# A change to a kernel

A Trainium2 kernel in raw Bass for eight cores. Each change is traced through the code before it is run; then its result is given, and at the end why.

## The inputs

From the reference program:

~~~python
D_MODEL = 1024
BATCH = 16
SEQ = 2048
DEPTH = 4
N_MIXERS = 3
D_FF = 4 * D_MODEL
N_GROUPS = 4
GROUP_DIM = D_MODEL // N_GROUPS
POOL_WINDOWS = (2, 4, 8, 16)
CONV_WIDTH = 31
CONV_PAD = CONV_WIDTH // 2
D_CONV = D_MODEL
NORM_EPS = 1e-6
LN_EPS = 1e-5
RES_SCALE = (2 * DEPTH) ** -0.5
kernel_name = 'hybrid_pool_conv_fourier_encoder'
def setup_inputs(seed: int = 0) -> dict:
    key = jax.random.key(seed)
    keys = iter(jax.random.split(key, 64))
    f32 = jnp.float32
    def dense(shape, fan_in, scale=1.0):
        return jax.random.normal(next(keys), shape, f32) * (scale * fan_in ** -0.5)
    def gain(n):
        return 1.0 + 0.02 * jax.random.normal(next(keys), (n,), f32)
    def bias(n):
        return 0.02 * jax.random.normal(next(keys), (n,), f32)
    inp = {'x': jax.random.normal(next(keys), (BATCH, SEQ, D_MODEL), f32)}
    def mlp_params(i):
        inp[f'l{i}_norm_mlp'] = gain(D_MODEL)
        inp[f'l{i}_mlp_up'] = dense((D_MODEL, D_FF), D_MODEL)
        inp[f'l{i}_mlp_down'] = dense((D_FF, D_MODEL), D_FF, RES_SCALE)
    def pool_params(i):
        inp[f'l{i}_norm_mix'] = gain(D_MODEL)
        inp[f'l{i}_pool_w_in'] = dense((D_MODEL, D_MODEL), D_MODEL)
        inp[f'l{i}_pool_w_group'] = dense((N_GROUPS, GROUP_DIM, GROUP_DIM), GROUP_DIM)
        inp[f'l{i}_pool_scale'] = gain(D_MODEL)
        inp[f'l{i}_pool_w_out'] = dense((D_MODEL, D_MODEL), D_MODEL, RES_SCALE)
        mlp_params(i)
    def conv_params(i):
        inp[f'l{i}_norm_mix'] = gain(D_MODEL)
        inp[f'l{i}_conv_w_in'] = dense((D_MODEL, 2 * D_CONV), D_MODEL)
        inp[f'l{i}_conv_dw'] = dense((CONV_WIDTH, D_CONV), CONV_WIDTH)
        inp[f'l{i}_conv_dw_bias'] = bias(D_CONV)
        inp[f'l{i}_conv_ln_g'] = gain(D_CONV)
        inp[f'l{i}_conv_ln_b'] = bias(D_CONV)
        inp[f'l{i}_conv_w_out'] = dense((D_CONV, D_MODEL), D_CONV, RES_SCALE)
        mlp_params(i)
    def fourier_params(i):
        inp[f'l{i}_norm_mix'] = gain(D_MODEL)
        inp[f'l{i}_fourier_w_in'] = dense((D_MODEL, D_MODEL), D_MODEL)
        inp[f'l{i}_fourier_w_out'] = dense((D_MODEL, D_MODEL), D_MODEL, RES_SCALE)
        mlp_params(i)
    pool_params(0)
    conv_params(1)
    fourier_params(2)
    pool_params(3)
    inp['final_norm'] = gain(D_MODEL)
    return inp
~~~

## The kernel

This version passes the check below. Parts that the changes do not touch are left out, as marked.

~~~python
import math
import numpy as np
import ml_dtypes
import concourse.bass as bass
import concourse.mybir as mybir
from concourse.bass_utils import run_bass_kernel_spmd
F32 = mybir.dt.float32
BF16 = mybir.dt.bfloat16
AF = mybir.ActivationFunctionType
ALU = mybir.AluOpType
POOL_WINDOWS = (2, 4, 8, 16)
CONV_W = 31
CONV_PAD = 15
NORM_EPS = 1e-6
LN_EPS = 1e-5
TT = 512
GRAN = 256
class Cfg:
    def __init__(self, S=2048, D=1024, FF=4096, NSEQ=2, kinds=("pool", "conv", "four", "pool"),
                 layer_ids=None, final=True, SL=512, arena_bytes=220160, dma_scratch=8192):
        self.S, self.D, self.FF, self.NSEQ = S, D, FF, NSEQ
        self.kinds = tuple(kinds)
        self.layer_ids = tuple(layer_ids) if layer_ids is not None else tuple(range(len(kinds)))
        self.final = final
        self.DC = D // 128
        self.GC = self.DC // 4
        self.DG = D // 4
        self.NT = S // TT
        self.TC = S // 128
        self.SL = SL
        self.arena_bytes = arena_bytes
        self.dma_scratch = dma_scratch
        assert D % 512 == 0 and S % TT == 0 and FF % SL == 0 and self.TC % 2 == 0
def vec_layout(cfg):
    lay, off = {}, 0
    def put(name, n):
        nonlocal off
        lay[name] = off
        off += n
    DC = cfg.DC
    for kind, li in zip(cfg.kinds, cfg.layer_ids):
# ... lines 42 to 54 left out
    for kind, li in zip(cfg.kinds, cfg.layer_ids):
# ... lines 56 to 66 left out
def pack_vecs(cfg, inputs):
    lay, nv = vec_layout(cfg)
    DC = cfg.DC
    V = np.zeros((128, nv), np.float32)
    def colmajor(v):
        return np.asarray(v, np.float32).reshape(DC, 128).T
    for name, off in lay.items():
# ... lines 74 to 89 left out
def const_tables(cfg):
# ... lines 91 to 96 left out
    DG, GC, S, TC, NT = cfg.DG, cfg.GC, cfg.S, cfg.TC, cfg.NT
# ... lines 98 to 111 left out
    def trig(f, tt_, kk):
        return f(2.0 * np.pi * ((np.outer(tt_, kk) % S).astype(np.float64)) / S)
# ... lines 114 to 118 left out
    so = trig(np.sin, np.concatenate([t[512:513], t[1:512]]), k1)
    def chunks(x):
        return x.reshape(x.shape[0] // 128, 128, x.shape[1]).transpose(1, 0, 2).reshape(128, -1)
# ... lines 122 to 126 left out
class Prog:
    ENG = ("pe", "act", "dve", "pool", "sp")
    def __init__(self):
        self.ops = {e: [] for e in self.ENG}
        self.lastw = {}
        self.readers = {}
        self.chan_ops = {}
        self.gcache = {}
        self.seq = 0
# ... lines 136 to 145 left out
        off = ap.offset % pstep if pstep > 0 else ap.offset
# ... lines 147 to 163 left out
    def add(self, eng, build, reads=(), writes=(), chan=None, group=None):
        op = Op()
        op.eng, op.build, op.chan, op.group, op.signal = eng, build, chan, group, False
# ... lines 167 to 169 left out
        def dep(d):
            if d is None:
                return
            if d.chan is None and d.eng == "pe" and eng == "pe" and chan is None:
                return
            if chan is not None and d.chan == chan and d.group == group:
                return
            key = ("c", d.chan) if d.chan else ("e", d.eng)
            cur = deps.get(key)
            if cur is None or d.seq > cur.seq:
                deps[key] = d
# ... lines 181 to 238 left out
    def sem_keys(self):
        keys = [("e", e) for e in self.ENG if any(o.chan is None for o in self.ops[e])]
        keys += [("c", ch) for ch in self.chan_ops]
        return keys
    def emit(self, block, sems, final_waits):
        attr = {"pe": "tensor", "act": "scalar", "dve": "vector", "pool": "gpsimd", "sp": "sync"}
        for e in self.ENG:
# ... lines 246 to 248 left out
            def body(eng, ops=ops, e=e):
                for op in ops:
                    for key, val in op.waits:
                        eng.wait_ge(sems[key], val)
                    ins = op.build(eng)
                    if op.chan:
                        ins.then_inc(sems[("c", op.chan)], 16)
                    elif op.signal:
                        ins.then_inc(sems[("e", e)], 1)
                if e == "sp":
                    for key, val in final_waits:
                        eng.wait_ge(sems[key], val)
            getattr(block, attr[e])(body)
def al(x, a=GRAN):
    return (x + a - 1) // a * a
class Rot:
    def __init__(self, items):
        self.items = list(items)
        self.i = 0
    def next(self):
        v = self.items[self.i % len(self.items)]
        self.i += 1
        return v
class Builder:
    def __init__(self, cfg):
        self.cfg = cfg
        self.P = Prog()
        self.nc = bass.Bass("TRN2", target_bir_lowering=False, dynamic_dma_scratch_size=cfg.dma_scratch)
        self.out_final = []
    def mm(self, out, lhsT, rhs, start, stop):
        self.P.add("pe", lambda e: e.matmul(out, lhsT, rhs, start=start, stop=stop),
                   reads=[lhsT, rhs], writes=[out])
    def act(self, out, in_, func, bias=None, scale=None, eng="act"):
        reads = [in_]
        kw = {}
        if bias is not None:
            kw["bias"] = bias
            if not isinstance(bias, (int, float)):
                reads.append(bias)
        if scale is not None:
            kw["scale"] = scale
            if not isinstance(scale, (int, float)):
                reads.append(scale)
        self.P.add(eng, lambda e: e.activation(out, in_, func, **kw), reads=reads, writes=[out])
    def tt(self, out, in0, in1, op, eng="dve"):
        self.P.add(eng, lambda e: e.tensor_tensor(out, in0, in1, op), reads=[in0, in1], writes=[out])
    def ts(self, out, in0, s1, op0, s2=None, op1=None, eng="dve"):
        reads = [in0] + [s for s in (s1, s2) if s is not None and not isinstance(s, (int, float))]
        if op1 is None:
            self.P.add(eng, lambda e: e.tensor_scalar(out, in0, s1, None, op0), reads=reads, writes=[out])
        else:
            self.P.add(eng, lambda e: e.tensor_scalar(out, in0, s1, s2, op0, op1), reads=reads, writes=[out])
    def scan(self, out, in0, in1, init=0.0):
        self.P.add("dve", lambda e: e.tensor_tensor_scan(out, in0, in1, init, ALU.add, ALU.subtract),
                   reads=[in0, in1] + ([] if isinstance(init, float) else [init]), writes=[out])
    def stt(self, out, in0, scalar, in1, op0, op1, eng="dve"):
        reads = [in0, in1] + ([] if isinstance(scalar, (int, float)) else [scalar])
        self.P.add(eng, lambda e: e.scalar_tensor_tensor(out, in0, scalar, in1, op0, op1),
                   reads=reads, writes=[out])
    def copy(self, out, in_, eng="dve"):
        if eng == "act":
            self.act(out, in_, AF.Copy)
        else:
            self.P.add(eng, lambda e: e.tensor_copy(out, in_), reads=[in_], writes=[out])
    def recip(self, out, in_):
        self.P.add("dve", lambda e: e.reciprocal(out, in_), reads=[in_], writes=[out])
    def memset(self, ap, val, eng="dve"):
        self.P.add(eng, lambda e: e.memset(ap, val), writes=[ap])
    def dma(self, q, chan, group, out, in_, **kw):
        return self.P.add(q, lambda e: e.dma_start(out=out, in_=in_, **kw), reads=[in_], writes=[out],
                          chan=chan, group=group)
    def view(self, off, dtype, dims):
        esz = 2 if dtype == BF16 else 4
        n = 1
        for d in dims:
            n *= d
        nb = n * esz
        assert off % 4 == 0 and nb % 4 == 0, (off, nb)
        assert off + nb <= self.cfg.arena_bytes, ("arena overflow", off, nb, self.cfg.arena_bytes)
        ap = self.arena[:, off // 4:(off + nb) // 4]
        if dtype != F32:
            ap = ap.bitcast(dtype)
        if len(dims) == 2:
            ap = ap.rearrange("p (a b) -> p a b", a=dims[0])
        elif len(dims) == 3:
            ap = ap.rearrange("p (a b c) -> p a b c", a=dims[0], b=dims[1])
        return ap
    def slab_plan(self):
        cfg = self.cfg
        D, DC, FF, SL, S = cfg.D, cfg.DC, cfg.FF, cfg.SL, cfg.S
        W = self.wdram
# ... lines 340 to 342 left out
        def rows(ap):
            return ap.rearrange("(kc p) n -> p kc n", p=128)
# ... lines 345 to 376 left out
    def w_issue(self):
        while self.w_issued < len(self.plan) and self.w_free[self.plan[self.w_issued][1]]:
            key, slot, pieces = self.plan[self.w_issued]
            self.w_free[slot] = False
            views = []
            for (off, dims, src) in pieces:
                dst = self.view(self.W_SLOTS[slot] + off, F32 if key[2] == "x" else BF16, dims)
                views.append(dst)
                self.dma("pool", f"w{slot}", key, dst, src)
            self.w_map[key] = (slot, views)
            self.w_issued += 1
    def w_get(self, *key):
        self.w_issue()
        return self.w_map[(self.seq_i,) + key][1]
    def w_release(self, *key):
        slot, _v = self.w_map[(self.seq_i,) + key]
        self.w_free[slot] = True
        self.w_issue()
    def vcol(self, name, c, n=1):
        o = self.vlay[name] + c
        return self.VEC[:, o:o + n]
    class NormState:
        def __init__(self, gname, final=False, seq=0, late=False):
            self.gname, self.final, self.seq, self.late = gname, final, seq, late
            self.pending = []
            self.pooled = set()
            self.xsrc = {}
            self.rsrc = None
            self.deferred = []
            self.done = set()
            self.after = None
            self.dst = {}
            self.pool_tiles = [True] * 4
    def square_sum(self, n, j, c, pooled):
        sl = slice(j * TT, (j + 1) * TT)
        def dst(k):
            if n.late:
                return self.SQT[:, k, :]
            return n.scr[:, k, :] if n.final and j == 3 else self.H[:, k, sl]
# ... lines 416 to 419 left out
        if c == self.cfg.DC - 1:
# ... lines 421 to 427 left out
            n.pending.append(j)
    def pre_chunk(self, n, j, c, pooled=True):
        self.square_sum(n, j, c, pooled)
        if n.late:
            sl = slice(j * TT, (j + 1) * TT)
            self.act(self.H[:, c, sl], self.X[:, c, sl], AF.Copy, scale=self.vcol(n.gname, c))
    def emit_pre(self, n, j):
        for c in range(self.cfg.DC):
            self.pre_chunk(n, j, c, False)
    def flush_stats(self, n):
        cfg = self.cfg
        if not n.pending:
            return
        j = n.pending.pop(0)
        sl = slice(j * TT, (j + 1) * TT)
        bank = self.rotS.next()
        if j in n.pooled:
            self.mm(bank, self.ONES, self.HL[0], True, False)
            self.mm(bank, self.ONES, self.HL[1], False, True)
            self.hl_used = False
        else:
            for c in range(cfg.DC):
                if n.late:
                    sq = self.SQT[:, c, :]
                else:
                    sq = n.scr[:, c, :] if n.final and j == 3 else self.H[:, c, sl]
                self.mm(bank, self.ONES, sq, c == 0, c == cfg.DC - 1)
        r = self.RT[j] if n.late or n.final and j < 3 or n.rsrc and j < 2 else bank
        self.act(r, bank, AF.Ln, bias=self.vcol("eps", 0), scale=1.0 / cfg.D)
        self.act(r, r, AF.Exp, scale=-0.5)
        if n.late:
            n.done.add(j)
            return
        if n.final:
            tail = n.after is None and j == cfg.NT - 1
            o = n.dst[j]
            if j < cfg.NT - 1:
                shape = [128, cfg.DC, TT]
                self.tt(o, self.X[:, :, sl], r.unsqueeze(1).broadcast_to(shape), ALU.mult, eng="pool")
                self.tt(o, o, self.vcol(n.gname, 0, cfg.DC).unsqueeze(2).broadcast_to(shape), ALU.mult, eng="pool")
            for c in range(cfg.DC):
                if j == cfg.NT - 1:
                    self.stt(o[:, c, :], self.X[:, c, sl], self.vcol(n.gname, c), r, ALU.mult, ALU.mult)
                if tail and c % 2 == 1 or not tail and c == cfg.DC - 1:
                    c0 = c - 1 if tail else 0
                    self.out_final.append(self.dma(
                        "sp", f"out{j}", ("o", n.seq, j),
                        self.outT[n.seq][c0 * 128:(c + 1) * 128, sl].rearrange("(c p) t -> p c t", p=128),
                        o[:, c0:c + 1, :]))
            if n.after is not None:
                self.load_x_tile(n.seq + 1, j)
            n.done.add(j)
            return
        def scale(c):
            x = n.xsrc[j][:, c, :] if j in n.xsrc else self.X[:, c, sl]
            self.stt(self.H[:, c, sl], x, self.vcol(n.gname, c), r, ALU.mult, ALU.mult)
            if c == cfg.DC - 1:
                n.done.add(j)
        self.dveq += [(scale, c) for c in range(cfg.DC)]
    def fin_hook(self, six, j, dc):
        n = self.nxt
        a = n.after
        if six and (dc == 3 and j in (1, 2) or dc == 7 and j == 3):
            self.flush_stats(n)
            if a is not None and j == 2:
                a.xsrc[2] = n.dst[0]
                self.dma("sp", "xs", ("xs", n.seq), n.dst[0],
                         self.xT[n.seq + 1][:, 2 * TT:3 * TT].rearrange("(c p) t -> p c t", p=128))
        if a is not None:
            if dc == 7 and six and j >= 2:
                self.emit_pre(a, j - 2)
            if dc == 3 and not six and j >= 2:
                self.flush_stats(a)
                if j == 3:
                    self.emit_pre(a, 2)
        if dc == 7 and not six:
            if j == 3:
                self.dve_pop()
            if j == 3 and a is not None:
                a.xsrc[3] = self.w_map[(n.seq + 1, self.cfg.layer_ids[0], "x")][1][0]
                self.emit_pre(a, 3)
                n.dst[3] = a.xsrc[3]
            self.emit_pre(n, j)
    def dve_pop(self, k=None):
        while self.dveq and k != 0:
            f, c = self.dveq.pop(0)
            f(c)
            k = None if k is None else k - 1
    def flush_post(self, n):
        self.flush_stats(n)
        self.dve_pop()
    def flush_now(self):
        self.flush_post(self.cur)
    def first_w(self, g):
        key, slot, pieces = self.plan[0]
        off, dims, src = pieces[0]
        dst = self.view(self.W_SLOTS[slot] + off, BF16, dims)
        q = dims[1] // 4
        self.dma("pool", f"wf{g}", key, dst[:, :, g * q:(g + 1) * q], src[:, :, g * q:(g + 1) * q])
        self.w_free[slot] = False
        self.w_map[key] = (slot, [dst])
        self.w_issued = 1
    def load_x_tile(self, s, j, q="sp"):
        sl = slice(j * TT, (j + 1) * TT)
        self.dma(q, f"xin{j}{q[0]}", ("x", s, j), self.X[:, :, sl],
                 self.xT[s][:, sl].rearrange("(c p) t -> p c t", p=128))
    def _ready(self, n, j, drain=True):
        if n is None:
            return
        if self.h_free:
            self.flush_stats(n)
            if drain:
                self.dve_pop()
            self.emit_pre(n, j)
        else:
            n.deferred.append(j)
    def x_ready(self, j):
        self._ready(self.nxt, j)
    def drain(self, n):
        if n is None:
            return
        assert self.h_free
        while n.deferred:
            self.flush_post(n)
            self.emit_pre(n, n.deferred.pop(0))
    def need_H(self, j):
        n = self.cur
        while j not in n.done:
            assert self.h_free
            if self.dveq:
                self.dve_pop()
            elif n.pending:
                self.flush_post(n)
            elif n.deferred:
                self.emit_pre(n, n.deferred.pop(0))
            else:
                raise AssertionError(("H tile never produced", j))
    def mlp(self, li, order):
        cfg = self.cfg
        DC, SL, NT = cfg.DC, cfg.SL, cfg.NT
        FCS = SL // 128
        nslab = cfg.FF // SL
        assert nslab >= 2
        flex = self.FLEX
        A = [self.view(flex + i * FCS * TT * 2, BF16, (FCS, TT)) for i in range(2)]
# ... lines 573 to 578 left out
        def up(i):
            s, j = steps[i]
            wu = self.w_get(li, s)[0]
            sl = slice(j * TT, (j + 1) * TT)
            a = A[i % 2]
            if s == 0:
                self.need_H(j)
            for fc in range(FCS):
                bank = self.rotU.next()
                for kc in range(DC):
                    self.mm(bank, wu[:, kc, fc * 128:(fc + 1) * 128], self.H[:, kc, sl], kc == 0, kc == DC - 1)
                t = Tr.next()
                self.stt(t, bank, 0.0, self.RT[j], ALU.max, ALU.mult)
                self.act(a[:, fc, :], t, AF.Square)
                self.dve_pop(1)
        def down(i):
            s, j = steps[i]
            wd = self.w_get(li, s)[1]
            sl = slice(j * TT, (j + 1) * TT)
            a = A[i % 2]
            for dc in range(DC):
                bank = self.rotD.next()
                for fc in range(FCS):
                    self.mm(bank, wd[:, fc, dc * 128:(dc + 1) * 128], a[:, fc, :], fc == 0, fc == FCS - 1)
                self.tt(self.X[:, dc, sl], self.X[:, dc, sl], bank, ALU.add)
                if dc % 2:
                    self.dve_pop(1)
                if s == nslab - 1 and self.nxt is not None and not self.nxt.final:
                    self.pre_chunk(self.nxt, j, dc, self.nxt.pool_tiles[j])
                if self.nxt is not None and self.nxt.final:
                    if s >= last:
                        self.fin_hook(s == last, j, dc)
                elif s == last and dc == 3 and self.nxt is not None:
                    self.flush_stats(self.nxt)
            if (s, j) == steps[i] and (i + 1 == len(steps) or all(t[0] != s for t in steps[i + 1:])):
                self.w_release(li, s)
        up(0)
        for i in range(len(steps)):
            if i + 1 < len(steps):
                up(i + 1)
            if i == 0 and self.cur.deferred:
                n = self.cur
                t = n.deferred.pop()
                self.flush_stats(n)
                for c in range(DC):
                    self.square_sum(n, t, c, True)
            down(i)
    def pool_layer(self, li):
        cfg = self.cfg
        DC, GC, DG, S, NT = cfg.DC, cfg.GC, cfg.DG, cfg.S, cfg.NT
        PL = 16
        L = PL + S + 8
        off = self.FLEX
        NU = 4
# ... lines 633 to 637 left out
        off = self.FLEX_END - L * 4 - DC * DG * 2
        T = self.view(off, F32, (L,))
        WGT = self.view(off, F32, (DC, DG)); off += L * 4
        WGS = self.view(off, BF16, (DC, DG)); off += DC * DG * 2
        CAR = self.CAR
        assert off <= self.FLEX_END and self.FLEX + DC * S * 2 + NU * L * 4 <= self.FLEX_END - L * 4 - DC * DG * 2
        (win,) = self.w_get(li, "in")
        if self.fin is None:
            self.dma("sp", "wgt", (li, self.seq_i), WGT, self.wdram[f"l{li}_pool_w_gt"])
        eo = self.vlay["edges"]
        chunks = [g * GC + oc for g in range(3, -1, -1) for oc in range(GC)]
# ... lines 649 to 651 left out
        def stageA(i, tiles):
            ci = chunks[i]
            u = Ub[i % NU]
            for j in tiles:
                self.need_H(j)
                bank = self.rotA.next()
                for kc in range(DC):
                    self.mm(bank, win[:, kc, ci * 128:(ci + 1) * 128], self.H[:, kc, j * TT:(j + 1) * TT],
                            kc == 0, kc == DC - 1)
                self.act(u[:, PL + j * TT:PL + (j + 1) * TT], bank, AF.Copy)
        N1 = (NT - 1) * TT - 8
        split = (0, 1, 2)
        def stageB(i, part=None):
            ci = chunks[i]
            g = ci // GC
# ... lines 667 to 698 left out
        def compose(g):
            bs = []
            for mc in range(GC):
                for nh in range(2):
                    bank = self.rotA.next()
                    for kd in range(GC):
                        self.mm(bank, WGS[:, g * GC + kd, mc * 128:(mc + 1) * 128],
                                wout[:, g * GC + kd, nh * 512:(nh + 1) * 512], kd == 0, kd == GC - 1)
                    bs.append((mc, nh, bank))
            for mc, nh, bank in bs:
                self.act(wout[:, g * GC + mc, nh * 512:(nh + 1) * 512], bank, AF.Copy)
        first = self.seq_i == 0 and li == cfg.layer_ids[0]
        begun = {}
        def wgs():
            for kc in range(DC):
                self.act(WGS[:, kc, :], WGT[:, kc, :], AF.Copy, scale=self.vcol(f"l{li}_pool_scale", kc))
# ... lines 715 to 771 left out
        ebanks = [self.rotA.next() for _ in range(6)]
# ... lines 773 to 775 left out
        for j in range(NT):
            sl = slice(j * TT, (j + 1) * TT)
            for oc in range(DC):
                if j == 0 and oc < 6:
                    bank = ebanks[oc]
                else:
                    bank = self.rotA.next()
                    for kc in range(DC):
                        self.mm(bank, wout[:, kc, oc * 128:(oc + 1) * 128], Pm[:, kc, sl], kc == 0, kc == DC - 1)
                self.tt(self.X[:, oc, sl], self.X[:, oc, sl], bank, ALU.add)
                if oc == DC - 1:
                    self.flush_stats(self.nxt)
                self.pre_chunk(self.nxt, j, oc)
        self.w_release(li, "out")
    def conv_layer(self, li):
        cfg = self.cfg
        DC, S, NT, D = cfg.DC, cfg.S, cfg.NT, cfg.D
        P8, NQ = 8, 5
        NG, TAU = D // 16, S // P8
        VW = TAU + 4
        base = self.H_OFF
        vp0 = base + DC * S * 2
        for i in range(NG // 2):
            assert base + (i + 1) * 2 * TAU * 4 <= vp0 + (2 * i + 2) * VW * 2
        VP = self.view(vp0, BF16, (NG, VW))
        CP = self.view(base, F32, (NG, TAU))
        r2 = al(vp0 + NG * VW * 2)
        off = r2
        VS = []
        for _i in range(2):
            VS.append(self.view(off, BF16, (P8, TAU))); off += S * 2
        SG = Rot([self.view(off + i * TT * 4, F32, (TT,)) for i in range(2)]); off += 2 * TT * 4
        WSEL = self.view(off, BF16, (NG * NQ, P8)); off += NG * NQ * P8 * 2
        TW = []
        NTW = 9
        for _i in range(NTW):
            TW.append(self.view(off, BF16, (2 * NQ, 16, P8))); off += 2 * NQ * 128 * 2
        SQP = []
        for _i in range(3):
            SQP.append(self.view(off, BF16, (2, 2, TAU))); off += 4 * TAU * 2
        assert off <= self.FLEX_END, (off, self.FLEX_END)
        off = r2
        ST = self.view(off, BF16, (DC, P8, TAU)); off += DC * S * 2
        SP2 = []
        for _i in range(8):
            SP2.append(self.view(off, BF16, (2, TAU))); off += 2 * TAU * 2
        MEAN = self.view(off, F32, (TAU,)); off += TAU * 4
        RSTD = self.view(off, F32, (TAU,)); off += TAU * 4
        MSQ = self.ACC[:, 0:TAU]
        assert off <= self.FLEX_END, (off, self.FLEX_END)
        self.memset(VP[:, :, 0:2], 0.0, eng="pool")
        self.memset(VP[:, :, VW - 2:VW], 0.0, eng="pool")
        self.dma("pool", "wx", (li, self.seq_i), WSEL, self.wdram[f"l{li}_conv_wsel"].rearrange(
            "p (a b) -> p a b", b=P8))
        wo0 = self.w_get(li, "in", 0), self.w_get(li, "in", 1)
        def build(i):
            self.tt(TW[i % NTW], self.MASK.rearrange("p (a b) -> p a b", a=16).unsqueeze(1)
                    .broadcast_to([128, 2 * NQ, 16, P8]),
                    WSEL[:, i * 2 * NQ:(i + 1) * 2 * NQ, :].unsqueeze(2).broadcast_to([128, 2 * NQ, 16, P8]),
                    ALU.mult, eng="pool" if i < NTW or i % 3 == 0 else "dve")
        def glu(c, tiles, pops=0):
            cs = slice((c % 4) * 128, (c % 4 + 1) * 128)
            wv, wgt = [w[:, :, cs] for w in wo0[c // 4]]
            v = VS[c % 2].rearrange("p s t -> p t s")
            for j in tiles:
                sl = slice(j * TT, (j + 1) * TT)
                self.need_H(j)
                bv = self.rotA.next()
                bg = self.rotA.next()
                for kc in range(DC):
                    self.mm(bg, wgt[:, kc, :], self.H[:, kc, sl], kc == 0, kc == DC - 1)
                for kc in range(DC):
                    self.mm(bv, wv[:, kc, :], self.H[:, kc, sl], kc == 0, kc == DC - 1)
                sg = SG.next()
                self.act(sg, bg, AF.Sigmoid)
                self.tt(v[:, j * 64:(j + 1) * 64, :], bv.rearrange("p (t s) -> p t s", s=P8),
                        sg.rearrange("p (t s) -> p t s", s=P8), ALU.mult)
                self.dve_pop(pops)
        def spread(c):
            for g in range(8):
                self.dma("sp", f"vp{c % 2}", (li, self.seq_i, c), VP[:, c * 8 + g, 2:2 + TAU],
                         VS[c % 2][16 * g:16 * g + 16, :, :])
        glu(0, [0, 1])
        self.flush_stats(self.cur)
        glu(0, [2], 2)
        glu(1, range(NT - 1), 2)
# ... lines 862 to 866 left out
        for c in range(2, DC):
# ... lines 868 to 872 left out
            if c % 4 == 3:
                self.w_release(li, "in", c // 4)
        (wout,) = self.w_get(li, "out")
        sbank = self.rotS.next()
        def stats(i):
            sq = SQP[i % 3]
            for h in range(2):
                self.mm(sbank, self.RONE, sq[:, h, :, :], i == 0 and h == 0, i == NG // 2 - 1 and h == 1)
        for i in range(NG // 2):
            bank = self.rotA.next()
            T = TW[i % NTW]
            for h in range(2):
                for q in range(NQ):
                    self.mm(bank[:, h * TAU:(h + 1) * TAU], T[:, h * NQ + q, :, :], VP[:, 2 * i + h, q:q + TAU],
                            q == 0, q == NQ - 1)
            if i + NTW < NG // 2:
                build(i + NTW)
            c2 = CP[:, 2 * i:2 * i + 2, :]
            self.tt(c2, bank.rearrange("p (a b) -> p a b", a=2),
                    self.vcol(f"l{li}_dwb", 2 * i, 2).unsqueeze(2).broadcast_to([128, 2, TAU]), ALU.add)
            self.copy(SQP[i % 3][:, :, 0, :], c2, eng="dve" if i % 4 == 3 else "act")
            self.act(SQP[i % 3][:, :, 1, :], c2, AF.Square)
            if i >= 2:
                stats(i - 2)
        stats(NG // 2 - 2)
        stats(NG // 2 - 1)
        self.ts(MEAN, sbank[:, 0:TAU], 1.0 / D, ALU.mult)
        self.tt(MSQ, MEAN, MEAN, ALU.mult)
        self.stt(RSTD, sbank[:, TAU:2 * TAU], 1.0 / D, MSQ, ALU.mult, ALU.subtract)
        self.act(RSTD, RSTD, AF.Ln, bias=self.vcol("eps", 1))
        self.act(RSTD, RSTD, AF.Exp, scale=-0.5)
        mb = MEAN.unsqueeze(1).broadcast_to([128, 2, TAU])
        rb = RSTD.unsqueeze(1).broadcast_to([128, 2, TAU])
        ebanks = [self.rotA.next() for _ in range(6)] + [self.rotS.next() for _ in range(2)]
        on_pool = range(2, NG // 2, 3)
        for i in on_pool:
            c2 = CP[:, 2 * i:2 * i + 2, :]
            self.tt(c2, c2, mb, ALU.subtract, eng="pool")
            self.tt(c2, c2, rb, ALU.mult, eng="pool")
        for i in range(NG // 2):
            c2 = CP[:, 2 * i:2 * i + 2, :]
            if i not in on_pool:
                self.tt(c2, c2, mb, ALU.subtract)
                self.tt(c2, c2, rb, ALU.mult)
            for h in range(2):
                g = 2 * i + h
                self.act(SP2[i % 8][:, h, :], c2[:, h, :], AF.Silu, bias=self.vcol(f"l{li}_lnb", g),
                         scale=self.vcol(f"l{li}_lng", g))
                c, gg = divmod(g, 8)
                self.dma("sp", f"sp{c % 2}", (li, self.seq_i, c), ST[16 * gg:16 * gg + 16, c, :, :],
                         SP2[i % 8][:, h, :])
            if i % 4 == 3:
                c = i // 4
                for oc in range(DC):
                    self.mm(ebanks[oc], wout[:, c, oc * 128:(oc + 1) * 128], ST[:, c, :, 0:64], c == 0, c == DC - 1)
        for j in range(NT):
            sl = slice(j * TT, (j + 1) * TT)
            for oc in range(DC):
                if j == 0:
                    bank = ebanks[oc]
                else:
                    bank = self.rotA.next()
                    for kc in range(DC):
                        self.mm(bank, wout[:, kc, oc * 128:(oc + 1) * 128], ST[:, kc, :, j * 64:(j + 1) * 64],
                                kc == 0, kc == DC - 1)
                x = self.X[:, oc, sl].rearrange("p (t s) -> p t s", s=P8)
                self.tt(x, x, bank.rearrange("p (s t) -> p t s", s=P8), ALU.add)
                if oc == DC - 1:
                    self.flush_stats(self.nxt)
                self.pre_chunk(self.nxt, j, oc)
        self.w_release(li, "out")
    def four_layer(self, li):
        cfg = self.cfg
        DC, GC, DG, S, NT, D = cfg.DC, cfg.GC, cfg.DG, cfg.S, cfg.NT, cfg.D
        assert GC == 2 and DG == 256 and S == 2048 and D == 1024
        NCOL = DG + 2
        off = self.FLEX
        WAB = self.view(off, BF16, (DC, 4, NCOL))
        QT = self.view(off, BF16, (4, 1026)); off = al(off + DC * 4 * NCOL * 2)
        AB = self.view(off, BF16, (17, 512)); off += 17 * 512 * 2
        A9 = self.view(off, BF16, (9, 128)); off = al(off + 9 * 128 * 2)
        PT = self.view(off, BF16, (5, 1026))
        HEb = [self.view(off + i * 2052, BF16, (1026,)) for i in range(2)]
        HOb = [self.view(off + 4104 + i * 2052, BF16, (1026,)) for i in range(2)]
        off = al(off + 5 * 1026 * 2)
        TB = self.view(off, BF16, (5 * 514 + 12 * 512,))
        CE = TB[:, 0:5 * 514].rearrange("p (a b) -> p a b", a=5)
        CO, SE, SO = [TB[:, 5 * 514 + i * 2048:5 * 514 + (i + 1) * 2048].rearrange("p (a b) -> p a b", a=4)
                      for i in range(3)]
        off = al(off + (5 * 514 + 12 * 512) * 2)
        W9 = self.view(off, BF16, (D,)); off += D * 2
        HX = self.view(off, BF16, (DC, 128)); off += DC * 128 * 2
# ... lines 965 to 967 left out
        (wt,) = self.w_get(li, "in")
        (wout,) = self.w_get(li, "out")
        WS = wt
        self.dma("sp", "tab", (li, self.seq_i), TB, self.dtab)
        self.dma("pool", "wx", (li, self.seq_i), W9, self.wdram[f"l{li}_fourier_w_out_x"])
        self.memset(HX, 0.0)
        n = 0
        def evac(out, in_, scale=None):
            nonlocal n
            if n % 2 == 0:
                if scale is None:
                    self.copy(out, in_, eng="act")
                else:
                    self.act(out, in_, AF.Copy, scale=scale)
            elif scale is None:
                self.copy(out, in_, eng="dve")
            else:
                self.ts(out, in_, scale, ALU.mult)
            n += 1
        def compose(dc):
            for g in range(4):
                bank = self.rotA.next()
                for kc in range(GC):
                    self.mm(bank[:, 0:NCOL], wt[:, g * GC + kc, dc * 128:(dc + 1) * 128], self.CSC[:, kc, :],
                            kc == 0, kc == GC - 1)
                self.copy(WAB[:, dc, g, :], bank[:, 0:NCOL], eng="act")
# ... lines 994 to 1006 left out
        def folds(kc):
            h = Hf[kc]
            he, ho, hc = HEb[kc % 2], HOb[kc % 2], Hc[kc]
            self.tt(he[:, 1:1024], h[:, 1:1024], h[:, 2047:1024:-1], ALU.add)
            self.tt(ho[:, 1:1024], h[:, 1:1024], h[:, 2047:1024:-1], ALU.subtract)
            self.tt(hc[:, 0, 1:512], he[:, 1:512], he[:, 1023:512:-1], ALU.add)
            self.tt(hc[:, 1, 1:512], he[:, 1:512], he[:, 1023:512:-1], ALU.subtract)
            self.tt(hc[:, 2, 1:512], ho[:, 1:512], ho[:, 1023:512:-1], ALU.subtract)
            self.tt(hc[:, 3, 1:512], ho[:, 1:512], ho[:, 1023:512:-1], ALU.add)
        def lhs(u, kc):
            if u == 16:
                return HX[:, kc, :]
            return Hc[kc][:, u // 4, (u % 4) * 128:(u % 4 + 1) * 128]
        def rhs(u, kc):
            o = 0 if (u < 8 or u == 16) else 128
            return WAB[:, kc, :, o:o + 128]
        first = [0, 4, 8, 12, 1, 5, 9, 13]
        banks = [self.rotA.next() for _ in range(6)] + [self.rotS.next() for _ in range(2)]
        for kc in range(DC):
# ... lines 1026 to 1045 left out
        UE, UO, VE, VO = (0, 1, 2, 3, 16), (4, 5, 6, 7), (8, 9, 10, 11), (12, 13, 14, 15)
        def ce_l(g, i):
            return AB[:, UE[i], g * 128:(g + 1) * 128] if g < 4 else A9[:, i, :]
        def co_l(g, i):
            return AB[:, UO[i], g * 128:(g + 1) * 128] if g < 4 else A9[:, 5 + i, :]
# ... lines 1051 to 1078 left out
        def we(g, oc):
            return WS[:, g, oc * 128:(oc + 1) * 128] if g < 4 else W9[:, oc * 128:(oc + 1) * 128]
        for oc in range(DC):
# ... lines 1082 to 1087 left out
        def hcopy(t, c):
            sl = slice(t * TT, (t + 1) * TT)
            self.act(self.H[:, c, sl], self.X[:, c, sl], AF.Copy, scale=self.vcol(n.gname, c))
        def square(t, c):
            self.square_sum(n, t, c, True)
# ... lines 1093 to 1133 left out
    def finish(self, s):
        cfg = self.cfg
        if not cfg.final:
            self.out_final.append(self.dma("sp", "out0", ("o", s), self.outT[s].rearrange("(c p) t -> p c t", p=128),
                                           self.X))
            return
        if self.cur.after is None:
            self.flush_stats(self.cur)
        else:
            self.fin = self.cur
    def build(self):
        cfg = self.cfg
        nc = self.nc
        DC, S, D = cfg.DC, cfg.S, cfg.D
        lay, nv = vec_layout(cfg)
        self.vlay = lay
        xT = nc.dram_tensor("xT", [cfg.NSEQ, D, S], F32, kind="ExternalInput").ap()
        vecs = nc.dram_tensor("vecs", [128, nv], F32, kind="ExternalInput").ap()
        cmat = nc.dram_tensor("cmat", [128, 384], BF16, kind="ExternalInput").ap()
        has_four = "four" in cfg.kinds
        if has_four:
            dftc = nc.dram_tensor("dftc", [128, cfg.GC, cfg.DG + 2], BF16, kind="ExternalInput").ap()
            self.dtab = nc.dram_tensor("dtab", [128, 5 * 514 + 12 * 512], BF16, kind="ExternalInput").ap()
        self.xT = xT
        self.wdram = {}
        for name, shape in weight_names(cfg):
            self.wdram[name] = nc.dram_tensor(name, list(shape), F32, kind="ExternalInput").ap()
        self.outT = nc.dram_tensor("outT", [cfg.NSEQ, D, S], F32, kind="ExternalOutput").ap()
        off = 0
        self.X_OFF = off; off += DC * S * 4
        self.H_OFF = off; off += DC * S * 2
        nvb = (nv * 4 + 16 + 3) // 4 * 4
        small = nvb + 384 * 2 + (cfg.GC * (cfg.DG + 2) * 2 if has_four else 0) + 2 * TT * 4
        self.W_SLOT = max(DC * cfg.SL * 2 + (cfg.SL // 128) * D * 2, DC * D * 2)
        self.W_SLOT = (self.W_SLOT + 255) // 256 * 256
        self.SM_OFF = (cfg.arena_bytes - small) // 256 * 256
        self.W_OFF = self.SM_OFF - 2 * self.W_SLOT
        self.FLEX = off
        self.FLEX_END = self.W_OFF
        assert self.FLEX_END > self.FLEX
        real_view = self.view
        with nc.allow_low_precision("bf16 matmul operands, fp32 accumulation"), \
                nc.sbuf_tensor("arena", [128, cfg.arena_bytes // 4], F32) as arena, \
                nc.psum_tensor("ps", [128, 8, TT], F32) as ps:
            self.arena = arena
            def flexview(off_, dtype, dims):
                return real_view(off_, dtype, dims)
            so = self.SM_OFF
            self.VEC = self.view(so, F32, (nv,))
            self.CAR = self.view(so + nv * 4, F32, (4,)); so += nvb
            CM = self.view(so, BF16, (384,)); so += 768
            self.ONES = CM[:, 0:128]
            self.MASK = CM[:, 128:256]
            self.RONE = CM[:, 256:384]
            if has_four:
                self.CSC = self.view(so, BF16, (cfg.GC, cfg.DG + 2)); so += cfg.GC * (cfg.DG + 2) * 2
            self.ACC = self.view(so, F32, (TT,)); so += TT * 4
            hl = self.view(so, BF16, (2, TT)); so += TT * 4
            self.HL = (hl[:, 0, :], hl[:, 1, :])
            self.hl_used = False
            assert so <= cfg.arena_bytes
            self.X = self.view(self.X_OFF, F32, (DC, S))
            self.H = self.view(self.H_OFF, BF16, (DC, S))
            banks = [ps[:, i, :] for i in range(8)]
            self.banks = banks
            self.rotS = Rot(banks[0:2])
            self.rotA = Rot(banks[2:8])
            self.dveq = []
            self.rotU = Rot(banks[2:5])
            self.rotD = Rot(banks[5:8])
            self.dma("sp", "c0", "c", self.VEC, vecs)
            self.dma("sp", "c0", "c", CM, cmat)
            if has_four:
                self.dma("sp", "c0", "c", self.CSC, dftc)
            self.h_free = True
            self.RT_OFF = self.FLEX + 14336
            self.RT = [self.view(self.RT_OFF + i * TT * 4, F32, (TT,)) for i in range(cfg.NT)]
            self.SQT = self.view(self.RT_OFF + cfg.NT * TT * 4, BF16, (DC, TT))
# ... lines 1212 to 1214 left out
            self.O = [self.view(o, F32, (DC, TT)) for o in (ooff, ooff, self.W_SLOTS[2], self.W_SLOTS[3])]
            assert ooff + DC * TT * 4 <= self.FLEX_END, (ooff, self.FLEX, self.FLEX_END, nv, self.SM_OFF)
            self.plan = self.slab_plan()
            self.w_issued = 0
            NS = Builder.NormState
# ... lines 1220 to 1272 left out
            P = self.P
# ... lines 1274 to 1280 left out
            with contextlib.ExitStack() as es:
                sems = {}
                for k in keys:
                    sems[k] = es.enter_context(nc.semaphore(f"s_{k[0]}_{k[1]}"))
# ... lines 1285 to 1287 left out
_KINDS = ("pool", "conv", "four", "pool")
def make_in_maps(cfg, inputs, x_shards):
# ... lines 1290 to 1301 left out
    for kind, li in zip(cfg.kinds, cfg.layer_ids):
# ... lines 1303 to 1320 left out
        DG = cfg.DG
# ... lines 1322 to 1336 left out
def kernel(**inputs):
    x = np.asarray(inputs["x"], np.float32)
    B, S, D = x.shape
    ncores = 8
    nseq = B // ncores
    cfg = Cfg(S=S, D=D, FF=4 * D, NSEQ=nseq, kinds=_KINDS, final=True)
# ... lines 1343 to 1350 left out
~~~

## The check

Each version is built for the chip and then run in the instruction-level simulator with its race detector on. The run must end, and the outputs must be finite and agree with the reference within bounds. A version can fail by a data race, a semaphore race, a deadlock, NaN or inf, wrong values, a read of memory that it has not written, or a refusal by the build. The simulator fills memory that was never written with NaN and refuses most reads of bytes that still belong to an earlier tile.

## Change 1, to the kernel above

~~~diff
--- before.py
+++ after.py
@@ -513,6 +513,10 @@
             f, c = self.dveq.pop(0)
             f(c)
             k = None if k is None else k - 1
+    def act_pop(self):
+        if self.actq:
+            f, j, c = self.actq.pop(0)
+            f(j, c)
     def flush_post(self, n):
         self.flush_stats(n)
         self.dve_pop()
@@ -558,6 +562,8 @@
                 self.dve_pop()
             elif n.pending:
                 self.flush_post(n)
+            elif self.actq:
+                self.act_pop()
             elif n.deferred:
                 self.emit_pre(n, n.deferred.pop(0))
             else:
@@ -591,6 +597,7 @@
                 self.stt(t, bank, 0.0, self.RT[j], ALU.max, ALU.mult)
                 self.act(a[:, fc, :], t, AF.Square)
                 self.dve_pop(1)
+                self.act_pop()
         def down(i):
             s, j = steps[i]
             wd = self.w_get(li, s)[1]
@@ -601,6 +608,7 @@
                 for fc in range(FCS):
                     self.mm(bank, wd[:, fc, dc * 128:(dc + 1) * 128], a[:, fc, :], fc == 0, fc == FCS - 1)
                 self.tt(self.X[:, dc, sl], self.X[:, dc, sl], bank, ALU.add)
+                self.act_pop()
                 if dc % 2:
                     self.dve_pop(1)
                 if s == nslab - 1 and self.nxt is not None and not self.nxt.final:
@@ -818,7 +826,7 @@
         ST = self.view(off, BF16, (DC, P8, TAU)); off += DC * S * 2
         SP2 = []
         for _i in range(8):
-            SP2.append(self.view(off, BF16, (2, TAU))); off += 2 * TAU * 2
+            SP2.append(self.view(off, BF16, (4, TAU // 2))); off += 2 * TAU * 2
         MEAN = self.view(off, F32, (TAU,)); off += TAU * 4
         RSTD = self.view(off, F32, (TAU,)); off += TAU * 4
         MSQ = self.ACC[:, 0:TAU]
@@ -901,46 +909,76 @@
         self.stt(RSTD, sbank[:, TAU:2 * TAU], 1.0 / D, MSQ, ALU.mult, ALU.subtract)
         self.act(RSTD, RSTD, AF.Ln, bias=self.vcol("eps", 1))
         self.act(RSTD, RSTD, AF.Exp, scale=-0.5)
-        mb = MEAN.unsqueeze(1).broadcast_to([128, 2, TAU])
-        rb = RSTD.unsqueeze(1).broadcast_to([128, 2, TAU])
-        ebanks = [self.rotA.next() for _ in range(6)] + [self.rotS.next() for _ in range(2)]
-        on_pool = range(2, NG // 2, 3)
-        for i in on_pool:
-            c2 = CP[:, 2 * i:2 * i + 2, :]
-            self.tt(c2, c2, mb, ALU.subtract, eng="pool")
-            self.tt(c2, c2, rb, ALU.mult, eng="pool")
-        for i in range(NG // 2):
-            c2 = CP[:, 2 * i:2 * i + 2, :]
-            if i not in on_pool:
-                self.tt(c2, c2, mb, ALU.subtract)
-                self.tt(c2, c2, rb, ALU.mult)
-            for h in range(2):
-                g = 2 * i + h
-                self.act(SP2[i % 8][:, h, :], c2[:, h, :], AF.Silu, bias=self.vcol(f"l{li}_lnb", g),
+        HT = TAU // 2
+        NQD = NG // 4
+        n = self.nxt
+        mb, rb = [[v[:, h * HT:(h + 1) * HT].unsqueeze(1).broadcast_to([128, 4, HT]) for h in range(2)]
+                  for v in (MEAN, RSTD)]
+        def quad(h, k):
+            return CP[:, 4 * k:4 * k + 4, h * HT:(h + 1) * HT]
+        def sub(h, k):
+            self.tt(quad(h, k), quad(h, k), mb[h], ALU.subtract)
+        def mul(h, k):
+            self.tt(quad(h, k), quad(h, k), rb[h], ALU.mult)
+        def silu(h, k):
+            buf = SP2[(h * NQD + k) % 8]
+            for m in range(4):
+                g = 4 * k + m
+                self.act(buf[:, m, :], quad(h, k)[:, m, :], AF.Silu, bias=self.vcol(f"l{li}_lnb", g),
                          scale=self.vcol(f"l{li}_lng", g))
                 c, gg = divmod(g, 8)
-                self.dma("sp", f"sp{c % 2}", (li, self.seq_i, c), ST[16 * gg:16 * gg + 16, c, :, :],
-                         SP2[i % 8][:, h, :])
-            if i % 4 == 3:
-                c = i // 4
-                for oc in range(DC):
-                    self.mm(ebanks[oc], wout[:, c, oc * 128:(oc + 1) * 128], ST[:, c, :, 0:64], c == 0, c == DC - 1)
-        for j in range(NT):
-            sl = slice(j * TT, (j + 1) * TT)
+                self.dma(*(("pool", f"sq{h}{c}") if g % 3 == 2 else ("sp", f"sp{h}{c}")), (li, self.seq_i),
+                         ST[16 * gg:16 * gg + 16, c, :, h * HT:(h + 1) * HT], buf[:, m, :])
+        def banks8():
+            return [self.rotA.next() for _ in range(6)] + [self.rotS.next() for _ in range(2)]
+        def part(banks, j, c):
             for oc in range(DC):
-                if j == 0:
-                    bank = ebanks[oc]
-                else:
-                    bank = self.rotA.next()
-                    for kc in range(DC):
-                        self.mm(bank, wout[:, kc, oc * 128:(oc + 1) * 128], ST[:, kc, :, j * 64:(j + 1) * 64],
-                                kc == 0, kc == DC - 1)
-                x = self.X[:, oc, sl].rearrange("p (t s) -> p t s", s=P8)
-                self.tt(x, x, bank.rearrange("p (s t) -> p t s", s=P8), ALU.add)
-                if oc == DC - 1:
-                    self.flush_stats(self.nxt)
-                self.pre_chunk(self.nxt, j, oc)
+                self.mm(banks[oc], wout[:, c, oc * 128:(oc + 1) * 128], ST[:, c, :, j * 64:(j + 1) * 64],
+                        c == 0, c == DC - 1)
+        def residual(j, oc, bank):
+            x = self.X[:, oc, j * TT:(j + 1) * TT].rearrange("p (t s) -> p t s", s=P8)
+            self.tt(x, x, bank.rearrange("p (s t) -> p t s", s=P8), ALU.add)
+        def whole(j, oc):
+            bank = self.rotA.next()
+            for kc in range(DC):
+                self.mm(bank, wout[:, kc, oc * 128:(oc + 1) * 128], ST[:, kc, :, j * 64:(j + 1) * 64],
+                        kc == 0, kc == DC - 1)
+            residual(j, oc, bank)
+        eb = banks8()
+        sub(0, 0)
+        sub(0, 1)
+        for k in range(NQD):
+            if k > 1:
+                sub(0, k)
+            mul(0, k)
+            silu(0, k)
+            if k % 2:
+                part(eb, 0, k // 2)
+        for k in range(NQD):
+            if k >= NQD - DC:
+                residual(0, k - NQD + DC, eb[k - NQD + DC])
+            sub(1, k)
+            mul(1, k)
+            silu(1, k)
+        for oc in range(DC):
+            whole(1, oc)
+            self.pre_chunk(n, 0, oc)
+        eb = banks8()
+        for c in range(DC):
+            part(eb, 2, c)
+        for oc in range(DC):
+            residual(2, oc, eb[oc])
+        for oc in range(DC):
+            whole(3, oc)
+            if oc == DC - 1:
+                self.flush_stats(n)
+            self.pre_chunk(n, 1, oc)
         self.w_release(li, "out")
+        def later(j, c):
+            if c == DC - 1:
+                self.flush_stats(n)
+            self.pre_chunk(n, j, c)
+        self.actq = [(later, j, c) for j in (2, 3) for c in range(DC)]
     def four_layer(self, li):
         cfg = self.cfg
         DC, GC, DG, S, NT, D = cfg.DC, cfg.GC, cfg.DG, cfg.S, cfg.NT, cfg.D
@@ -1166,7 +1204,7 @@
         small = nvb + 384 * 2 + (cfg.GC * (cfg.DG + 2) * 2 if has_four else 0) + 2 * TT * 4
         self.W_SLOT = max(DC * cfg.SL * 2 + (cfg.SL // 128) * D * 2, DC * D * 2)
         self.W_SLOT = (self.W_SLOT + 255) // 256 * 256
-        self.SM_OFF = (cfg.arena_bytes - small) // 256 * 256
+        self.SM_OFF = (cfg.arena_bytes - small - GRAN) // 256 * 256
         self.W_OFF = self.SM_OFF - 2 * self.W_SLOT
         self.FLEX = off
         self.FLEX_END = self.W_OFF
@@ -1187,6 +1225,7 @@
             self.RONE = CM[:, 256:384]
             if has_four:
                 self.CSC = self.view(so, BF16, (cfg.GC, cfg.DG + 2)); so += cfg.GC * (cfg.DG + 2) * 2
+            so = al(so)
             self.ACC = self.view(so, F32, (TT,)); so += TT * 4
             hl = self.view(so, BF16, (2, TT)); so += TT * 4
             self.HL = (hl[:, 0, :], hl[:, 1, :])
@@ -1199,6 +1238,7 @@
             self.rotS = Rot(banks[0:2])
             self.rotA = Rot(banks[2:8])
             self.dveq = []
+            self.actq = []
             self.rotU = Rot(banks[2:5])
             self.rotD = Rot(banks[5:8])
             self.dma("sp", "c0", "c", self.VEC, vecs)
~~~

### Trace

1. Hunks in order:
 - `act_pop` runs one deferred `(f, j, c)` from the new `actq`.
 - `need_H` may drain `actq`. `up` and `down` pop one item per `fc` or `dc`.
 - The `SP2` buffers become `(4, TAU // 2)`.
 - The normalisation tail of `conv_layer` works on time halves `h` and quads `k`. All `sub`/`mul` run on VectorE. Scatter DMAs use channels `sp{h}{c}` and `sq{h}{c}`, group `(li, seq_i)`. The output projection is reordered, and norm work for tiles 2 and 3 goes into `actq`.
 - `SM_OFF` drops by GRAN and `ACC` is aligned.
 - `actq` is initialised.

2. Shapes. S=2048, so TAU=256, HT=128, NG=64, NQD=16. `quad(h,k)` is [128,4,128] fp32, matching `mb[h]` and `rb[h]`. The two halves times 16 quads cover each of 64 groups by 256 columns once. SP2 has 4·128·2 = 1024 bytes, and the old 2·256·2 is the same. The DMA source is 128×128 and the destination 16×8×128, both 16384 elements, with the order partition = 8·pp + s as before. Token = 8t + s, so h=0 feeds tiles 0 and 1 (t 0..127), and h=1 feeds tiles 2 and 3.

3. Does any quad miss its subtraction? `sub(0, 0)` and `sub(0, 1)` come first, then `if k > 1: sub(0, k)`. So k=0 gets sub, mul, silu; k=2 gets sub in its own trip; k=15 likewise. Half 1 runs all three per trip. Each quad is subtracted once and multiplied once.

4. SP2 reuse. The index is `(h * NQD + k) % 8`. Quad k=8 rewrites buffer 0, last read by the DMAs of k=0, channels `sp00`/`sq00`. Their groups end with k=1 (g=4..7), issued well earlier. At h=1, k=0 the buffer belongs to h=0, k=8, c=4, whose group ended at k=9. A wait for a whole group therefore never needs a later instruction here.

5. When does `part(eb, 0, c)` read ST? It runs at odd k, c = k//2, after g=8c..8c+7 of half 0. It reads columns 0:64, in half 0. ST starts at r2: 98304 + 64·260·2 = 131584 = 514·256. Rows are 512 bytes and halves 256, so each half row is exactly one granule. Half 1 writes do not share its granules if strided rows are listed singly.

6. Could the two DMA channels into one ST granule wait on each other? For c=0, g=2 and g=5 go to `sq00` on the Pool queue and the other six to `sp00`. All eight write the same byte range in different 16-partition bands. The exemption `d.chan == chan and d.group == group` does not cover sp against sq. If tracking ignored partitions, g=2 would depend on the `sp00` group, which includes g=3, and g=3 on `sq00`: a possible cycle when waits take group totals. `off = ap.offset % pstep` shows the byte part only. Whether a partition band is also in the key, and how the wait value is formed, lies in left-out lines. The printed lines do not establish the cycle. This stays the open risk.

7. Pool-issued scatter. A [128, 128] bf16 source to SBUF with no cast and no transpose is legal from GpSimd. Nothing claims order between the SP and Pool DMAs. Each (h,c) channel has its own semaphore and one group per sequence, so increments of another c or h cannot fill its count. At most 32 names replace the two `sp` ones. The Trainium skill gives 256 hardware semaphores per core, of which some are reserved; the visible channels add some dozens, so the count fits.

8. PSUM. `eb = banks8()` takes all eight banks. The stats bank was read by the MEAN and RSTD instructions earlier in program order. Residuals 0..7 run at k=8..15 (`k >= NQD - DC`), so every bank is evacuated before `whole(1, 0)`. The second `banks8()` follows eight evacuated wholes. `flush_stats(n)` in the tile 3 loop takes a `rotS` bank after all `residual(2, oc)`. Each bank holds one accumulation group at a time, started by `c == 0`.

9. Does early norm work overwrite CP? CP covers 65536..131072, which overlaps H, RT (from 112640) and SQT (120832..129024). The first `pre_chunk(n, 0, oc)` comes after the whole h=1 loop, so every silu has read CP. Writes to H then carry dependencies on those reads.

10. HL and ACC order. Tile 0 becomes pending at oc=7 of the tile 1 loop. It is flushed at oc=7 of the tile 3 loop, before `pre_chunk(n, 1, 7)` refills HL. Tile 1 is then pending. `later(2, 7)` flushes before its own last chunk, and `later(3, 7)` likewise. An empty `pending` returns harmlessly if `need_H` flushed first. Chunks 0..6 of the next tile preceded the flush in the old code too, so SQT and ACC reuse is the same pattern.

11. MLP start. `need_H(0)` finds tile 0 done. Assuming order 0,1,2,3, `up(0)` pops tile 2 chunks 0..3; `up(1)` calls `need_H(1)`, which flushes pending tile 1, then its four pops finish chunks 4..7. `down(0)` pops tile 3's eight chunks; its last one flushes tile 2. `need_H(3)` flushes tile 3. With another order, `need_H` pops `actq` until the tile is done. The step order is left out, but every tile passes `need_H` at s == 0.

12. Can `down` change X before a deferred chunk reads it? `down` of tile 2 follows its `up`, which passed `need_H(2)`, so all eight squares and H copies of that tile are already issued. The same holds for tile 3. `RT[j]` is written by the flush before `stt(t, bank, 0.0, self.RT[j], ...)`. `actq` is empty long before slab 7 begins the next norm's squares, so ACC is not shared.

13. Space. W_SLOT is 16384. FLEX_END is about 220160 − 5896 − nvb − 256 − 32768 = 181240 − nvb, rounded down. The first conv layout ends at 131584 + 8192 + 4096 + 5120 + 23040 + 6144 = 178176; the second ends at 174592. The pool assert needs 176608. The limit is nvb at most 3064, about 766 columns. The visible names (gains, 192 conv columns, eps) total some 280 before `edges`. The exact total cannot be formed because `vec_layout` is partly left out. `so = al(so)` adds at most 252 bytes, within the GRAN reserved.

14. Removed Pool arithmetic. The waits between Pool and VectorE on CP go with it. VectorE now makes all of CP, and each `mul` after `sub` is an ordinary tracked same-engine dependency. The `act` reads wait for VectorE.

15. Weighing: no printed line yields a fault. The riskiest new access is the split scatter of one ST granule over SP and Pool channels. Disjoint partition bands keep it free of a data race, and group boundaries by (h,c) close the reader's side. The leftover doubt is a wait cycle if the unseen tracker ignores partitions, then space. The forecast is a pass.

Verdict before the run: it passes the check (chance of passing: 72 in 100).

### Result

The version deadlocked.

~~~text
DeadlockException: Deadlock detected!
simulate(): machine quiescent with 5 timeline(s) still parked — deadlock:
  Core 0: SP waits for PL, PL waits for SP.
  Core 0: SP is stuck at I-46760 (EventSemaphore, just before kernel.py:318): s_c_sq00 (Sem122) is 0 and must be >= 32. PL I-44855 (DMACopy, kernel.py:318) would add 16, but comes 1 instruction after I-44854, where PL is stuck; 3 more instructions would add to it.
  Core 0: PL is stuck at I-44854 (EventSemaphore, just before kernel.py:318): s_c_sp00 (Sem121) is 32 and must be >= 96. SP I-46761 (DMACopy, kernel.py:318) would add 16, but comes 1 instruction after I-46760, where SP is stuck; 9 more instructions would add to it.
  Core 0: DVE is stuck at I-35458 (EventSemaphore, just before kernel.py:294): s_e_pe (Sem100) is 839 and must be >= 840. PE I-4274 (Matmult, kernel.py:279) would add 1, but comes 66 instructions after I-4208, where PE is stuck; 4597 more instructions would add to it.
  Core 0: ACT is stuck at I-27517 (EventSemaphore, just before kernel.py:292): s_c_sp00 (Sem121) is 32 and must be >= 96. SP I-46761 (DMACopy, kernel.py:318) would add 16, but comes 1 instruction after I-46760, where SP is stuck; 9 more instructions would add to it.
  Core 0: PE is stuck at I-4208 (EventSemaphore, just before kernel.py:279): s_c_sp00 (Sem121) is 32 and must be >= 96. SP I-46761 (DMACopy, kernel.py:318) would add 16, but comes 1 instruction after I-46760, where SP is stuck; 9 more instructions would add to it.
~~~

## Trying a fix

Step 6 found it: SP, at g=3 of half 0, quarter `c`=0, needs `s_c_sq00` >= 32, both Pool copies; Pool, at g=2, needs `s_c_sp00` >= 96, all six SP copies, while it is 32. `if g % 3 == 2` splits one group; choosing by `c` keeps each whole.

~~~diff
--- before.py
+++ after.py
@@ -928,5 +928,5 @@
                          scale=self.vcol(f"l{li}_lng", g))
                 c, gg = divmod(g, 8)
-                self.dma(*(("pool", f"sq{h}{c}") if g % 3 == 2 else ("sp", f"sp{h}{c}")), (li, self.seq_i),
+                self.dma(*(("pool", f"sq{h}{c}") if c % 3 == 2 else ("sp", f"sp{h}{c}")), (li, self.seq_i),
                          ST[16 * gg:16 * gg + 16, c, :, h * HT:(h + 1) * HT], buf[:, m, :])
         def banks8():
~~~

All eight copies into one `(h, c)` block now share channel and group, so `add` exempts them from each other, and every later wait names a group already issued. Pool keeps `c` 2 and 5, and the semaphores fall to 16. The arena is unchanged and the build already accepted it. What remains is a fault behind the deadlock, in the `actq` order or in the left-out tracker's treatment of half rows; neither shows in printed lines. Chance of passing: 85 in 100.

The patched version passed the check.

The run confirms that keeping each `(h, c)` group on one channel, and so on one queue, removes the wait cycle; the patched version was not run on a chip. It cures the fault, giving up the split of one block over two queues: Pool now carries 16 of 64 copies per half, not 21. "quarter `c`=0": `c` runs over eight chunks. "the semaphores fall to 16" counts only the scatter channels.

## Why change 1 failed

The deciding rule is the kernel's own: between two DMAs, `dep` drops a dependency only for the same channel and group. That the tracker ignores partition bands and waits for group totals is read from the message, since those lines are left out. Before the change, all eight copies of a `c` shared channel `sp{c % 2}` and one group. A chip would hang too, because `emit` puts these waits into both instruction streams.

The trace in hindsight. Step 6 reached the failure exactly, "g=2 would depend on the `sp00` group, which includes g=3, and g=3 on `sq00`", and then set it aside as not established. Step 15 then leaned on the favourable case without support.

Printed code pointed the other way. `off = ap.offset % pstep` takes the partition out of the offset. The `d.group == group` exemption is what group totals require, because a DMA that waited for the total of its own group would never be issued. The earlier kernel's one channel and one group for each `c` kept all writes of one ST chunk within that exemption.

Step 4's "A wait for a whole group therefore never needs a later instruction here" holds for SP2 reuse, which is all that it examined. It does not hold for the writers of one ST range, and step 6 did not carry the test through to a conclusion. Step 15 offered disjoint bands and reader boundaries as closure; neither concerns the writer-to-writer waits, so its forecast of a pass was wrong. The patched version passes with the rest of the change in place.

To carry over. When a change splits one DMA group over two channels in a kernel with its own dependency tracker, test every pair of its copies for a tracked overlap, even with disjoint partitions. If waits take group totals, a tracked overlap with interleaved issue makes one copy wait for a later copy on the other channel, which itself waits for the first.
